# A change to a kernel

A Trainium2 kernel in Tile for eight cores. Each change is traced through the code before it is run; then its result is given, and at the end why.

## The inputs

From the reference program:

~~~python
D_MODEL = 1024
BATCH = 1
SEQ = 256
DEPTH = 2
N_MIXERS = 2
N_ATTN_LAYERS = (DEPTH + 1) // 2
N_HGRN_LAYERS = DEPTH // 2
DILATED_GROUPS = ((128, 1), (512, 4), (2048, 16))
N_GROUPS = len(DILATED_GROUPS)
ATTN_HEADS = 8
ATTN_HEAD_DIM = D_MODEL // ATTN_HEADS
ATTN_WIDTH = ATTN_HEADS * ATTN_HEAD_DIM
NUM_BUCKETS = 32
MAX_DISTANCE = 2048
HGRN_HEADS = 8
HGRN_KDIM = 128
HGRN_VDIM = D_MODEL // HGRN_HEADS
HGRN_FWD = HGRN_HEADS * HGRN_KDIM
HGRN_CHUNK = 64
FFN_HIDDEN = ((8 * D_MODEL // 3 + 255) // 256) * 256
RMS_EPS = 1e-6
kernel_name = "hybrid_dilated_attn_hgrn2_swiglu_adaln"
_drawn_inputs = setup_float32
def setup_float32(seed: int = 0) -> dict:
    key = jax.random.key(0)
    ks = jax.random.split(key, 20)
    f32 = jnp.float32
    def nrm(k, shape, fan_in, mult=1.0):
        return jax.random.normal(k, shape, f32) * (mult * fan_in ** -0.5)
    def gain(k, shape):
        return 1.0 + 0.05 * jax.random.normal(k, shape, f32)
    return {
        "x": jax.random.normal(ks[0], (BATCH, SEQ, D_MODEL), f32),
        "c": jax.random.normal(ks[1], (BATCH, D_MODEL), f32),
        "rel_bias": 0.5 * jax.random.normal(ks[2], (NUM_BUCKETS, N_GROUPS * ATTN_HEADS), f32),
        "ada_w": nrm(ks[3], (DEPTH, D_MODEL, 6 * D_MODEL), D_MODEL, 0.5),
        "ada_b": 0.02 * jax.random.normal(ks[4], (DEPTH, 6 * D_MODEL), f32),
        "norm_mix": gain(ks[5], (DEPTH, D_MODEL)),
        "norm_ffn": gain(ks[6], (DEPTH, D_MODEL)),
        "attn_w_qkv": nrm(ks[7], (N_ATTN_LAYERS, D_MODEL, N_GROUPS * 3 * ATTN_WIDTH), D_MODEL),
        "attn_w_out": nrm(ks[8], (N_ATTN_LAYERS, ATTN_WIDTH, D_MODEL), ATTN_WIDTH),
        "attn_q_gain": gain(ks[9], (N_ATTN_LAYERS, N_GROUPS, ATTN_HEAD_DIM)),
        "attn_k_gain": gain(ks[10], (N_ATTN_LAYERS, N_GROUPS, ATTN_HEAD_DIM)),
        "hgrn_w_in": nrm(ks[11], (N_HGRN_LAYERS, D_MODEL, 2 * HGRN_FWD + 2 * D_MODEL), D_MODEL),
        "hgrn_w_out": nrm(ks[12], (N_HGRN_LAYERS, D_MODEL, D_MODEL), D_MODEL),
        "hgrn_gnorm": gain(ks[13], (N_HGRN_LAYERS, HGRN_VDIM)),
        "hgrn_lower_bounds": jax.random.normal(ks[14], (DEPTH, HGRN_FWD), f32),
        "ffn_w1": nrm(ks[15], (DEPTH, D_MODEL, FFN_HIDDEN), D_MODEL),
        "ffn_w3": nrm(ks[16], (DEPTH, D_MODEL, FFN_HIDDEN), D_MODEL),
        "ffn_w2": nrm(ks[17], (DEPTH, FFN_HIDDEN, D_MODEL), FFN_HIDDEN),
    }
def setup_float32(seed=0):
    import zlib
    import numpy as np
    out = dict(_drawn_inputs(seed))
    spreads = {}
    factors = {'norm_mix': 4.039,
     'attn_q_gain': 8.0,
     'attn_k_gain': 8.0,
     'hgrn_gnorm': 5.375,
     'hgrn_lower_bounds': 3.429,
     'norm_ffn': 3.932}
    for name, (base, spread) in spreads.items():
        noise = np.random.default_rng([zlib.crc32(name.encode()), seed]).standard_normal(out[name].shape)
        drawn = base * np.exp(spread * noise) if base else spread * noise
        out[name] = __import__('jax').numpy.asarray(drawn.astype(out[name].dtype))
    for name, factor in factors.items():
        out[name] = (out[name] * factor).astype(out[name].dtype)
    return out
def setup_inputs():
    return {k: jnp.asarray(v).astype(jnp.bfloat16) for k, v in setup_float32(0).items()}
~~~

## The kernel

This version passes the check below. Parts that the changes do not touch are left out, as marked.

~~~python
import numpy as np
import concourse.bass as bass
from concourse import mybir
BF = mybir.dt.bfloat16
FH = mybir.dt.float16
F32 = mybir.dt.float32
ACT = mybir.ActivationFunctionType
ALU = mybir.AluOpType
AX = mybir.AxisListType
CORES = ("core_a", "core_b", "hbm")
EPS = 1e-6
def input_shard_spec():
    return {
        "norm_ffn": (None, CORES),
        "hgrn_lower_bounds": (None, CORES),
        "attn_w_out": (None, None, CORES),
        "hgrn_w_out": (None, None, CORES),
        "ffn_w1": (None, None, CORES),
        "ffn_w3": (None, None, CORES),
        "ffn_w2": (None, None, CORES),
    }
def t5_bucket(n):
    n = np.asarray(n, dtype=np.int64)
    large = 16 + (np.log(np.maximum(n, 1) / 16) / np.log(2048 / 16) * 16).astype(np.int64)
    return np.where(n < 16, n, np.minimum(large, 31)).astype(np.int32)
def bias_onehot():
    oh = np.zeros((33, 3, 384), np.float32)
    for g, (window, dil) in enumerate(((128, 1), (512, 4), (2048, 16))):
        steps = window // dil
        buckets = t5_bucket(np.arange(steps + 1) * dil)
        for y in range(384):
            d = 255 - y
            if d >= 0 and d % dil == 0 and d // dil <= steps:
                oh[buckets[d // dil], g, y] = 1.0
            else:
                oh[32, g, y] = 1.0
    return oh
def level_masks():
    m = np.zeros((128, 6, 32), np.float32)
    s = np.arange(128)[:, None] % 32
    t = np.arange(32)[None, :]
    m[:, 0, :] = s == t
    for l in range(1, 6):
        h = 1 << (l - 1)
        m[:, l, :] = (s // (2 * h) == t // (2 * h)) & (s % (2 * h) < h) & (t % (2 * h) >= h)
    return m
def kernel(tc, ins, outs):
# ... lines 48 to 50 left out
    PE, V, S, G, SP = nc.tensor, nc.vector, nc.scalar, nc.gpsimd, nc.sync
    out = outs[0]
    oh_c = nc.inline_tensor(bias_onehot().astype(bf), name="bias_onehot")
    mask_c = nc.inline_tensor(level_masks().astype(bf), name="level_masks")
    id_c = nc.inline_tensor(np.eye(128, dtype=np.float32).astype(bf), name="identity")
    from contextlib import ExitStack
    with ExitStack() as es:
# ... lines 58 to 60 left out
        dr = es.enter_context(tc.tile_pool(name="dr", bufs=1, space=bass.MemoryType.DRAM))
        tmp = es.enter_context(tc.sbuf_pool(name="tmp", bufs=2))
        def T(name, shape, dt=BF, tag=None):
            return sb.tile(shape, dt, name=name, **({"tag": tag} if tag else {}))
        def TT(name, shape, dt=BF):
            return tmp.tile(shape, dt, name=name, tag=name)
        def bank(shape, dt=F32):
            return ps.tile(shape, dt, name="bank", tag="bank")
        recv_m0a = T("recv_m0a", [128, 8, 2], F32)
        recv_m0b = T("recv_m0b", [128, 8, 4], F32)
        recv_m1a = T("recv_m1a", [128, 8, 2], F32)
# ... lines 72 to 87 left out
        def exchange(dst, src, mode="repeat", pattern="R p f -> S p R f", view=None):
            sem = sems[id(dst)]
            inc = cc.remote_dma_broadcast_einops(dst[:] if view is None else view, src, remote_sem=sem, **{mode: pattern})
            cc.wait_inc(sem, inc, acquire=[dst[:]])
# ... lines 92 to 106 left out
        S.dma_start(out=vc[:], in_=ins["c"][0].rearrange("(k p) -> k p", p=128))
        S.dma_start(out=ident[:], in_=id_c[:, :])
# ... lines 109 to 112 left out
        for k in range(0, 8, 4):
            SP.dma_start(out=w0a[:, k : k + 4], in_=asrc[0][:, k : k + 4, bass.ds(pid * 256, 256)])
        SP.dma_start(out=vb[:], in_=ins["ada_b"][0][bass.ds(pid * 256, 256)].rearrange("(k p) -> k p", p=128))
        wbank = psw.tile([128, 512], F32, name="wbank")
        def warm(n):
            for _ in range(n):
                PE.matmul(wbank[:], lhsT=wz[:, 0:128], rhs=wz[:], start=True, stop=True)
# ... lines 120 to 127 left out
        def load_wq(g, sections):
            step = 2 if g == 0 and sections == (0, 1) else 4
            for k in range(0, 8, step):
                for j in sections:
                    SP.dma_start(out=wq[:, g, k : k + step, j], in_=wsrc[g][:, k : k + step, j, bass.ds(pid * 128, 128)])
        load_wq(0, (0, 1))
        load_wq(1, (0, 1))
# ... lines 135 to 142 left out
        warm_act = T("warm_act", [1, 2], F32)
        S.activation(out=warm_act[:, 1:2], in_=mhalf[0:1, 0:1], func=ACT.Tanh)
        ident16 = T("ident16", [128, 128], FH)
        ident32 = T("ident32", [128, 128], F32)
        V.tensor_copy(ident16[:], ident[:])
        G.tensor_copy(ident32[:], ident[:])
        def transpose_rows(src, n):
            p = bank([128, n], BF)
            PE.transpose(p[:], src[0:n, :], ident[0:n, 0:n])
            return p
        def rsqrt_act(dst, src, n):
            t = TT(f"ms_ln{n}", [128, n], F32)
            S.activation(out=t[:], in_=src, func=ACT.Ln, bias=epsb[:])
            S.activation(out=dst, in_=t[:], func=ACT.Exp, scale=-0.5)
        def rsqrt_eps(dst, src, n=2):
            t = TT(f"ms_eps{n}", [128, n], F32)
            V.tensor_scalar(out=t[:], in0=src, scalar1=EPS, scalar2=None, op0=ALU.add)
            G.tensor_tensor(out=dst, in0=t[:], in1=mhalf[:, 0:n], op=ALU.pow)
        warm(3)
        p = transpose_rows(vc, 8)
        vct = T("vct", [128, 8], F32)
        V.tensor_scalar(out=vct[:], in0=p[:], scalar1=0.5, scalar2=None, op0=ALU.mult)
        tct = T("tct", [128, 8], F32)
        S.activation(out=tct[:], in_=vct[:], func=ACT.Tanh)
        cact = T("cact", [128, 8], FH)
        V.scalar_tensor_tensor(out=cact[:], in0=tct[:], scalar=1.0, in1=vct[:], op0=ALU.add, op1=ALU.mult)
        S.preload_act_table_set("natural_log_exp_and_others")
        def name_of(i):
            return i.ins.name if hasattr(i, "ins") else i.name
        def hold(load, until):
            dep = mybir.DependencyInfo(mybir.DependencyClass.Sync, mybir.DependencyReason.DATA)
            tc.add_manual_dep(load.ins, until, dep, reason="loads behind the exchange")
        def gemv(w, n):
            p = bank([128, n])
            for f in range(n):
                for k in range(8):
                    PE.matmul(p[:, f : f + 1], lhsT=w[:, k, f * 128 : (f + 1) * 128], rhs=cact[:, k : k + 1], start=k == 0, stop=k == 7)
            return p
        def send_mod(p, n, b, name, dst):
            m = T(name, [128, n], F32)
            i = V.tensor_tensor(out=m[:], in0=p[:], in1=b, op=ALU.add)
            exchange(dst, m[:])
            return i
        ssx = T("ssx", [128, 2], F32)
        junk = T("junk", [128, 1024])
        junk_v = T("junk_v", [128, 1024])
        S.activation(out=junk[:], in_=xt[:, 0], func=ACT.Square, scale=1.0 / 32, accum_out=ssx[:, 0:1])
        V.scalar_tensor_tensor(out=junk_v[:], in0=xt[:, 1], scalar=1.0 / 1024, in1=xt[:, 1], op0=ALU.mult, op1=ALU.mult, accum_out=ssx[:, 1:2])
        rsx = T("rsx", [128, 2], F32)
        rsqrt_act(rsx[:], ssx[:], 2)
        relo = T("relo", [33, 3])
        V.tensor_copy(relo[:], relb.rearrange("b (g h) -> b g h", g=3)[:, :, bass.ds(pid_v, 1)].squeeze(2))
        warm(8)
        p = transpose_rows(vb, 2)
        vbt = T("vbt", [128, 2], F32)
        V.tensor_copy(vbt[:], p[:])
        p = gemv(w0a, 2)
        send_mod(p, 2, vbt[:], "m0a", recv_m0a)
        rows = T("rows", [1, 3, 384])
        for g in range(3):
            prow = bank([1, 384])
            PE.matmul(prow[:], lhsT=relo[:, g : g + 1], rhs=oh[:, g], start=True, stop=True)
            S.copy(rows[:, g], prow[:])
        scratch = dr.tile([1, 3, 384], BF, name="scratch")
        SP.dma_start(out=scratch[:], in_=rows[:])
        load_wq(2, (0, 1))
        bias = T("bias", [128, 3, 256])
        sap = scratch[:]
        SP.dma_start(out=bias[:], in_=bass.AP(sap.tensor, sap.offset, [[1, 128], [384, 3], [1, 256]]))
        for g in range(3):
            load_wq(g, (2,))
# ... lines 214 to 223 left out
        V.tensor_copy(vet[:], p[:])
        warm(0)
        gains = T("gains", [128, 6], F32)
        V.tensor_scalar(out=gains[:, 0:3], in0=vet[:, 8:11], scalar1=128.0**-0.5, scalar2=None, op0=ALU.mult)
# ... lines 228 to 237 left out
        for r, src in vrows:
            SP.dma_start(out=vl[r : r + src.shape[0], :], in_=src)
        w0b = T("w0b", [128, 8, 512], tag="ada_b")
        for k in range(0, 8, 2):
            SP.dma_start(out=w0b[:, k : k + 2], in_=asrc[0][:, k : k + 2, bass.ds(pid * 512 + 2048, 512)])
        xo = T("xo", [128, 2, 128])
        V.tensor_copy(xo[:], xt[:, :, bass.ds(pid_v * 128, 128)])
        wo = [T("wo0", [128, 8, 128]), T("wo1", [128, 8, 128])]
        def load_wo(l, nm):
            first = None
            for k in range(0, 8, 2):
                i = SP.dma_start(out=wo[l][:, k : k + 2], in_=ins[nm][0].rearrange("(k p) n -> p k n", p=128)[:, k : k + 2])
                first = first or i
            return first
        load_wo(0, "attn_w_out")
        wf = [T(f"wf{l}", [128, 5632], tag="wq" if l else None) for l in range(2)]
        w1 = [t[:, 0:2816].rearrange("p (k n) -> p k n", k=8) for t in wf]
# ... lines 255 to 257 left out
        def up(w, k, j):
            if j == 2:
                return w[:, k, 256:352]
            return w[:, k, 0:256].rearrange("p (m two) -> p two m", two=2)[:, j]
        def load_up(l, step, which=(0, 1)):
            first = None
            for e in which:
                w, nm = ((w1, "ffn_w1"), (w3, "ffn_w3"))[e]
                for k in range(0, 8, step):
                    i = SP.dma_start(out=w[l][:, k : k + step], in_=ins[nm][l].rearrange("(k p) n -> p k n", p=128)[:, k : k + step])
                    first = first or i
            return first
        def load_down(l, part, half):
            r = slice(4 * half, 4 * half + 4)
            rows = ins["ffn_w2"][l].rearrange("(r q) n -> q r n", q=352)
            if part == 0:
                return SP.dma_start(out=wA[l][:, r], in_=rows[0:256, r].rearrange("(p j) r n -> p r j n", j=2))
            return SP.dma_start(out=wB[l][:, r], in_=rows[256:352, r])
        load_up(0, 1, (0,))
        w1a = T("w1a", [128, 8, 256], tag="ada_a")
        def load_w1a():
            for k in range(0, 8, 4):
                SP.dma_start(out=w1a[:, k : k + 4], in_=asrc[1][:, k : k + 4, bass.ds(pid * 256, 256)])
        wh = T("wh", [128, 8, 4, 128])
        hsrc = ins["hgrn_w_in"][0].rearrange("(k p) (s c) -> p k s c", p=128, s=4)
        masks = T("masks", [128, 6, 32])
        def load_wh(s, half, until=None):
            k = slice(4 * half, 4 * half + 4)
            i = SP.dma_start(out=wh[:, k, s], in_=hsrc[:, k, s, bass.ds(pid * 128, 128)])
            if until:
                hold(i, until)
        w1b = T("w1b", [128, 8, 512], tag="ada_b")
        def load_w1b():
            first = None
            for k in range(0, 8, 2):
                i = SP.dma_start(out=w1b[:, k : k + 2], in_=asrc[1][:, k : k + 2, bass.ds(pid * 512 + 2048, 512)])
                first = first or i
            return first
        mod0 = recv_m0a[:].rearrange("p r f -> p (r f)")
        a0 = T("a0", [128, 8], F32)
        V.scalar_tensor_tensor(out=a0[:], in0=mod0[:, 8:16], scalar=1.0, in1=vet[:, 0:8], op0=ALU.add, op1=ALU.mult)
        hT = T("hT", [128, 8, 256], FH, tag="th")
        for k in range(8):
            src = xnT[where[k][0]][:, where[k][1]]
            if k % 2:
                S.activation(out=hT[:, k], in_=src, func=ACT.Identity, scale=a0[:, k : k + 1], bias=mod0[:, k : k + 1])
            else:
                V.tensor_scalar(out=hT[:, k], in0=src, scalar1=a0[:, k : k + 1], scalar2=mod0[:, k : k + 1], op0=ALU.mult, op1=ALU.add)
# ... lines 306 to 315 left out
        def qk_mm(g, banks, ks=range(8)):
            for k in ks:
                for t in range(2):
                    PE.matmul(banks[t][:], lhsT=hT[:, k, t * 128 : (t + 1) * 128], rhs=wq[:, g, k, 0:2], start=k == 0, stop=k == 7)
        def v_mm(a, b, ts=(0, 1), ks=range(8)):
            for t in ts:
                for k in ks:
                    PE.matmul(vbank[t][:, a:b], lhsT=hT[:, k, t * 128 : (t + 1) * 128], rhs=wq[:, a:b, k, 2], start=k == 0, stop=k == 7)
        def qk_norm(g, banks):
# ... lines 325 to 327 left out
            for t in range(2):
                for j in range(2):
                    S.activation(out=junk[:, 0:128], in_=banks[t][:, j], func=ACT.Square, scale=128.0**-0.5, accum_out=st[:, t, j : j + 1])
            rsqrt_act(rq[:].rearrange("p t j -> p (t j)"), st[:].rearrange("p t j -> p (t j)"), 4)
            for j in range(2):
# ... lines 333 to 335 left out
                else:
                    S.mul(qn[:, 1, j], banks[1][:, j], rq[:, 1, j : j + 1])
            return qn
        flip = T("flip", [128, 128])
        V.tensor_copy(flip[:], bass.AP(ident[:].tensor, ident[:].offset + 127, [ident[:].ap[0], [-1, 128]]))
        def turn(g, qn):
# ... lines 342 to 349 left out
            else:
                S.mul(qTn[:], tp[0][:].rearrange("p t s -> p (t s)"), gains[:, g : g + 1])
            V.tensor_scalar(out=kTn[:], in0=tp[1][:].rearrange("p t s -> p (t s)"), scalar1=gains[:, 3 + g : 4 + g], scalar2=None, op0=ALU.mult)
            return qTn, kTn
        def bias_mm(g):
            s0 = sc0[:, g]
            s1 = sc1[0][:, g] if g < 2 else sc1[1][:]
            PE.matmul(s0, lhsT=flip[:], rhs=bias[:, g, 128:256], start=True, stop=False)
            PE.matmul(s1, lhsT=flip[:], rhs=bias[:, g], start=True, stop=False)
        def scores(g, qTn, kTn):
            s0 = sc0[:, g]
            s1 = sc1[0][:, g] if g < 2 else sc1[1][:]
            PE.matmul(s1, lhsT=qTn[:, 128:256], rhs=kTn[:], start=False, stop=True)
            PE.matmul(s0, lhsT=qTn[:, 0:128], rhs=kTn[:, 0:128], start=False, stop=True)
        nm = T("nm", [128, 4], F32)
        def pair():
            return [bank([128, 2, 128]), bank([128, 2, 128])]
# ... lines 367 to 383 left out
        V.tensor_reduce(out=nm[:, 2:3], in_=sc1[0][:].rearrange("p g s -> p (g s)"), axis=AX.X, op=ALU.max, negate=True)
# ... lines 385 to 397 left out
        pT1 = T("pT1", [128, 3, 2, 128], FH)
        oT = [[T(f"oT{l}{h}", [128, 128], FH) for h in range(2)] for l in range(2)]
        def inverse(t):
            V.reciprocal(rl[:, t : t + 1], ll[:, t : t + 1])
            V.tensor_scalar(out=dg[:, t], in0=ident[:], scalar1=rl[:, t : t + 1], scalar2=None, op0=ALU.mult)
        V.tensor_reduce(out=nm[:, 0:1], in_=sc0[:].rearrange("p g s -> p (g s)"), axis=AX.X, op=ALU.max, negate=True)
        S.activation(out=p0[:], in_=sc0[:], func=ACT.Exp, bias=nm[:, 0:1], accum_out=ll[:, 0:1])
        V.tensor_reduce(out=nm[:, 3:4], in_=sc1[1][:], axis=AX.X, op=ALU.max, negate=True)
        V.tensor_tensor(out=nm[:, 1:2], in0=nm[:, 2:3], in1=nm[:, 3:4], op=ALU.min)
        S.activation(out=p1[:, 0:2], in_=sc1[0][:], func=ACT.Exp, bias=nm[:, 1:2], accum_out=ll[:, 2:3])
        S.activation(out=p1[:, 2], in_=sc1[1][:], func=ACT.Exp, bias=nm[:, 1:2], accum_out=ll[:, 3:4])
        inverse(0)
        V.tensor_copy(vg[:, 0], vbank[0][:])
        S.copy(vg[:, 1], vbank[1][:])
        p = transpose_rows(vl, 16)
        vlt = T("vlt", [128, 16], F32)
        b = bank([128, 3, 128])
        for g in range(3):
            PE.matmul(b[:, g], lhsT=p0[:, g], rhs=dg[:, 0], start=True, stop=True)
        warm(2)
        V.tensor_copy(pT0[:], b[:])
        V.tensor_copy(vlt[:], p[:])
        V.tensor_tensor(out=ll[:, 1:2], in0=ll[:, 2:3], in1=ll[:, 3:4], op=ALU.add)
        op = bank([128, 128])
        for g in range(3):
            PE.matmul(op[:], lhsT=vg[:, 0, g], rhs=pT0[:, g], start=g == 0, stop=g == 2)
        V.tensor_copy(oT[0][0][:], op[:])
        exchange(recv_o[0][0], oT[0][0][:])
        inverse(1)
        gm = bank([128, 4])
        def gemv_part(p, w, fs):
            for f in fs:
                for k in range(8):
                    PE.matmul(p[:, f : f + 1], lhsT=w[:, k, f * 128 : (f + 1) * 128], rhs=cact[:, k : k + 1], start=k == 0, stop=k == 7)
        gemv_part(gm, w0b, (0, 1, 2, 3))
        send_mod(gm, 4, vlt[:, 6:10], "m0b", recv_m0b)
        for h in range(2):
            b = bank([128, 3, 128])
# ... lines 436 to 439 left out
            else:
                S.copy(pT1[:, :, h], b[:])
        p = bank([128, 256], BF)
        for t in range(2):
            PE.transpose(p[:, t * 128 : (t + 1) * 128], xo[:, t], ident[:])
        warm(2)
        xr = T("xr0", [128, 256], F32)
        V.tensor_copy(xr[:], p[:])
        op = bank([128, 128])
        for h in range(2):
            for g in range(3):
                PE.matmul(op[:], lhsT=vg[:, h, g], rhs=pT1[:, g, h], start=g + h == 0, stop=g + h == 3)
        i = V.tensor_copy(oT[0][1][:], op[:])
        exchange(recv_o[0][1], oT[0][1][:])
        hold(load_up(0, 1, (1,)), name_of(i))
        mo0 = T("mo0", [128, 4], F32)
        mo1 = T("mo1", [128, 6], F32)
        def pick(dst, src):
            V.tensor_copy(dst, src[:].rearrange("p r f -> p (r f)").rearrange("p (s r) -> p s r", r=8)[:, :, bass.ds(pid_v, 1)].squeeze(2))
        pick(mo0[:], recv_m0b)
        stages = [
            (mo0[:, 0:1], mo0[:, 2:3], mo0[:, 1:2], vlt[:, 0:1]),
            (mo0[:, 3:4], mo1[:, 1:2], mo1[:, 0:1], vlt[:, 2:3]),
            (mo1[:, 2:3], mo1[:, 4:5], mo1[:, 3:4], vlt[:, 1:2]),
        ]
        HALF = (slice(0, 128), slice(128, 256))
        paid = {}
        def prepare_x(i, xr):
            gate, sc, sh, gain = stages[i]
            a = T(f"a_{i}", [128, 2], F32)
            V.scalar_tensor_tensor(out=a[:, 0:1], in0=sc, scalar=1.0, in1=gain, op0=ALU.add, op1=ALU.mult)
            V.tensor_tensor(out=a[:, 1:2], in0=a[:, 0:1], in1=gate, op=ALU.mult)
            ax = T(f"ax{i}", [128, 256], F32, tag="ax")
            V.tensor_scalar(out=ax[:], in0=xr[:], scalar1=a[:, 0:1], scalar2=None, op0=ALU.mult)
            pay = [T(f"pay{i}{h}", [128, 128 if h else 130]) for h in range(2)]
            V.tensor_copy(pay[0][:, 128:130], sh.to_broadcast([128, 2]))
            xnew = T(f"xnew{i}", [128, 256], F32)
            return gate, a, ax, pay, xr, xnew
        def share_x(i, h, yp, prep):
            gate, a, ax, pay, xr, xnew = prep
            paid[i, h] = V.scalar_tensor_tensor(out=pay[h][:, 0:128], in0=yp, scalar=a[:, 1:2], in1=ax[:, HALF[h]], op0=ALU.mult, op1=ALU.add)
            exchange(recv_x[i][h], pay[h][:])
            V.scalar_tensor_tensor(out=xnew[:, HALF[h]], in0=yp, scalar=gate, in1=xr[:, HALF[h]], op0=ALU.mult, op1=ALU.add)
            sq = TT("sqx", [128, 128])
            S.activation(out=sq[:], in_=xnew[:, HALF[h]], func=ACT.Square)
            return sq
        def share_s(i, h, sq):
            sp = bank([128, 1])
            PE.matmul(sp[:], lhsT=sq[:], rhs=ones_c[:], start=True, stop=True)
            sr = T(f"sr{i}{h}", [128, 1], F32)
            totalled[i, h] = name_of(V.tensor_scalar(out=sr[:], in0=sp[:], scalar1=EPS / 8, scalar2=None, op0=ALU.add))
            exchange(recv_s[i][h], sr[:])
        arrived, totalled = {}, {}
        def rstd_diag(i, h):
            m = TT("rs_m", [128, 1], F32)
            ins_ = V.tensor_reduce(out=m[:], in_=recv_s[i][h][:].rearrange("p r t -> p t r"), axis=AX.X, op=ALU.add)
            arrived[i, h] = name_of(ins_)
            r = TT("rs_r", [128, 1], F32)
            G.tensor_tensor(out=r[:], in0=m[:], in1=mhalf[:, 0:1], op=ALU.pow)
            return r
        def rstd_spread(r):
            d = TT("rs_d", [128, 128], F32)
            S.mul(d[:], ident32[:], r[:])
            return d
        def rstd_row(d, p, rstd, h):
            PE.matmul(p[:, h], lhsT=ones32[:], rhs=d[:], start=True, stop=True)
            S.copy(rstd[:, h], p[:, h])
        def project(i, h, p, w):
            n = 128 if h else 129
            for k in range(8):
                PE.matmul(p[:, 0:n], lhsT=w[k], rhs=recv_x[i][h][:, k, 0:n], start=k == 0, stop=k == 7)
        def out_proj(l, h):
            p = bank([128, 128])
            for k in range(8):
                PE.matmul(p[:], lhsT=wo[l][:, k], rhs=recv_o[l][h][:, k], start=k == 0, stop=k == 7)
            return p
        def ffn(l, i, sq_b, early, mid, late, after):
# ... lines 517 to 521 left out
            def proj(h, j, which=(0, 1)):
                n = sizes[j]
                if (h, j) not in hs:
                    hs[h, j] = bank([128, 2, 128 if h else 130])
                for e in which:
                    w = (w1, w3)[e][l]
                    project(i, h, hs[h, j][:n, e], [up(w, k, j) for k in range(8)])
            def flush():
                if todo:
                    h, j, args = todo.pop()
                    i = V.scalar_tensor_tensor(out=u[h][j][:], **args)
                    exchange(recv_u[2 * l + h][j], u[h][j][:])
                    after(h, j, name_of(i))
            def gate_up(h, j):
                n = sizes[j]
                b = hs[h, j]
                t = TT("t13", [128, 2, 128], F32)
                s1 = TT("s1", [128, 128], F32)
                if h == 0:
                    V.tensor_copy(cc_[:n, j], b[:n, :, 128])
                V.tensor_tensor(out=t[:n], in0=b[:n, :, 0:128], in1=rstd[:n, h].unsqueeze(1).to_broadcast([n, 2, 128]), op=ALU.mult)
                S.activation(out=s1[:n], in_=t[:n, 0], func=ACT.Silu, bias=cc_[:n, j, 0:1])
                flush()
                todo.append((h, j, dict(in0=t[:n, 1], scalar=cc_[:n, j, 1:2], in1=s1[:n], op0=ALU.add, op1=ALU.mult)))
            rp = bank([128, 2, 128])
            if l == 0:
                proj(0, 0, (0,))
                share_s(i, 1, sq_b)
                d = rstd_spread(rstd_diag(i, 0))
                proj(0, 1, (0,))
                proj(0, 2, (0,))
                proj(0, 0, (1,))
                rstd_row(d, rp, rstd, 0)
                proj(0, 1, (1,))
            else:
                proj(0, 0, (0,))
                share_s(i, 1, sq_b)
                d = rstd_spread(rstd_diag(i, 0))
                proj(0, 0, (1,))
                proj(0, 1)
                rstd_row(d, rp, rstd, 0)
            r = rstd_diag(i, 1)
            gate_up(0, 0)
            d = rstd_spread(r)
            proj(0, 2, (1,) if l == 0 else (0, 1))
            gate_up(0, 1)
            proj(1, 0, (0,))
            rstd_row(d, rp, rstd, 1)
            proj(1, 0, (1,))
            gate_up(0, 2)
            early()
            proj(1, 1)
            gate_up(1, 0)
            proj(1, 2)
            gate_up(1, 1)
            mid()
            gate_up(1, 2)
            flush()
            late()
        def columns(l, y, t, j):
            n = sizes[j]
            for r in range(8):
                w, u = (wA[l][:, r, j] if j < 2 else wB[l][:, r]), recv_u[2 * l + t][j][:, r]
                PE.matmul(y[:], lhsT=u if l else w, rhs=w if l else u, start=j == r == 0, stop=j == 2 and r == 7)
        prep = prepare_x(0, xr)
        sq_a = share_x(0, 0, out_proj(0, 0)[:], prep)
        warm(3)
        y = out_proj(0, 1)
        share_s(0, 0, sq_a)
        sq = share_x(0, 1, y[:], prep)
        lb = T("lb", [128, 8], F32)
        V.tensor_tensor(out=lb[:, 0:1], in0=vlt[:, 4:5], in1=vlt[:, 5:6], op=ALU.max)
        V.tensor_scalar(out=lb[:, 1:3], in0=vlt[:, 4:6], scalar1=lb[:, 0:1], scalar2=None, op0=ALU.subtract)
        S.activation(out=lb[:, 3:5], in_=lb[:, 1:3], func=ACT.Exp)
        S.activation(out=warm_act[:, 1:2], in_=mhalf[0:1, 0:1], func=ACT.Silu)
        xr = prep[-1]
        G.memset(amf[:], 0.0)
        hold(load_down(0, 0, 0), name_of(paid[0, 1]))
        load_down(0, 0, 1)
        load_w1a()
        load_down(0, 1, 0)
        load_down(0, 1, 1)
        ya = [bank([128, 128])]
        def mid0():
            columns(0, ya[0], 0, 0)
        hb = T("hb", [128, 4], F32)
        def early0():
            V.tensor_tensor(out=lb[:, 5:6], in0=lb[:, 3:4], in1=lb[:, 4:5], op=ALU.add)
            V.reciprocal(lb[:, 6:7], lb[:, 5:6])
            V.tensor_tensor(out=hb[:, 0:1], in0=lb[:, 4:5], in1=lb[:, 6:7], op=ALU.mult)
            V.tensor_scalar(out=hb[:, 1:2], in0=hb[:, 0:1], scalar1=-0.5, scalar2=0.5, op0=ALU.mult, op1=ALU.add)
            V.tensor_tensor(out=hb[:, 2:3], in0=hb[:, 0:1], in1=hb[:, 1:2], op=ALU.add)
            V.tensor_scalar(out=hb[:, 3:4], in0=hb[:, 1:2], scalar1=-1.0, scalar2=None, op0=ALU.mult)
            p = bank([128, 2])
            gemv_part(p, w1a, (0, 1))
            send_mod(p, 2, vlt[:, 10:12], "m1a", recv_m1a)
        preps = []
        def late0():
            pick(mo1[:, 0:2], recv_m1a)
            preps.append(prepare_x(1, xr))
        def after0(h, j, op):
            for s, half in {(0, 1): ((1, 0), (1, 1)), (1, 0): ((0, 0),), (1, 1): ((0, 1),), (1, 2): ((2, 0),)}.get((h, j), ()):
                load_wh(s, half, op)
        ffn(0, 0, sq, early0, mid0, late0, after0)
        prep = preps[0]
        columns(0, ya[0], 0, 1)
        columns(0, ya[0], 0, 2)
        sq = share_x(1, 0, ya[0][:], prep)
        load_wh(2, 1, name_of(paid[1, 0]))
        ya.append(bank([128, 128]))
        columns(0, ya[1], 1, 0)
        columns(0, ya[1], 1, 1)
        share_s(1, 0, sq)
        warm(2)
        columns(0, ya[1], 1, 2)
        sq_b = share_x(1, 1, ya[1][:], prep)
        load_wh(3, 0, name_of(paid[1, 1]))
        xr = prep[-1]
        suf = T("suf", [128, 256], F32)
        th = T("th", [128, 4, 256], F32, tag="th")
        hc = T("hc", [128, 4], F32)
        kk = T("kk", [128, 256], F32)
        qq = T("qq", [128, 256], F32)
        pre = T("pre", [128, 256], F32)
        pb = [T(f"pb{l}", [128, 256 >> l], F32) for l in range(8)]
        tf = T("tf", [128, 256], F32)
        fb = T("fb", [128, 128], F32)
        hrstd = T("hrstd", [128, 2, 128], F32)
        rp = bank([128, 2, 128])
        fq = [bank([128, 2, 130]) for _ in range(2)]
        vg2 = [bank([128, 2, 130]) for _ in range(2)]
        def ph(s, h):
            return fq[h][:, s] if s < 2 else vg2[s - 2][:, h]
        def two(t):
            return t.rearrange("p (h s) -> p h s", h=2)
        def hproj(s, h):
            project(1, h, ph(s, h), [wh[:, k, s] for k in range(8)])
        def forget(h):
            c = HALF[h]
            if h:
                V.tensor_tensor(out=th[:, 1, c], in0=fb[:], in1=rp[:, 1], op=ALU.mult)
            else:
                V.tensor_tensor(out=th[:, 1, c], in0=ph(1, h)[:, 0:128], in1=hrstd[:, h], op=ALU.mult)
            S.activation(out=tf[:, c], in_=th[:, 1, c], func=ACT.Tanh, bias=hc[:, 1:2], scale=0.5)
            V.tensor_tensor(out=th[:, 0, c], in0=ph(0, h)[:, 0:128], in1=hrstd[:, h], op=ALU.mult)
            V.tensor_scalar(out=pb[0][:, c], in0=tf[:, c], scalar1=hb[:, 1:2], scalar2=hb[:, 2:3], op0=ALU.mult, op1=ALU.add)
            V.tensor_scalar(out=kk[:, c], in0=tf[:, c], scalar1=hb[:, 3:4], scalar2=hb[:, 1:2], op0=ALU.mult, op1=ALU.add)
        def query(h):
            c = HALF[h]
            S.activation(out=qq[:, c], in_=th[:, 0, c], func=ACT.Silu, bias=hc[:, 0:1])
        hproj(1, 0)
        d = rstd_spread(rstd_diag(1, 0))
        share_s(1, 1, sq_b)
        hproj(0, 0)
        rstd_row(d, rp, hrstd, 0)
        V.tensor_scalar(out=hc[:, 1:2], in0=ph(1, 0)[:, 128:129], scalar1=0.5, scalar2=None, op0=ALU.mult)
        V.tensor_copy(hc[:, 0:1], ph(0, 0)[:, 128:129])
        d = rstd_spread(rstd_diag(1, 1))
        forget(0)
        hproj(0, 1)
        hproj(1, 1)
        S.copy(fb[:], ph(1, 1)[:, 0:128])
        rstd_row(d, rp, hrstd, 1)
        query(0)
        hproj(2, 0)
        G.memset(suf[:], 1.0)
        load_wh(3, 1, totalled[1, 1])
        SP.dma_start(out=masks[:], in_=mask_c[:, :, :])
        load_w1b()
        load_wo(1, "hgrn_w_out")
        load_up(1, 2)
        load_down(1, 0, 0)
        load_down(1, 0, 1)
        forget(1)
        query(1)
        def values(s):
            V.tensor_copy(hc[:, s : s + 1], ph(s, 0)[:, 128:129])
            V.tensor_tensor(out=two(th[:, s]), in0=vg2[s - 2][:, :, 0:128], in1=hrstd[:], op=ALU.mult)
        S.copy(zq[0][:], qq[:])
        S.copy(zk[0][:], kk[:])
        hproj(2, 1)
        hproj(3, 0)
        hproj(3, 1)
        vT = T("vT", [128, 256])
        vh = T("vh", [128, 2, 128])
        sg = T("sg", [128, 256], F32)
        sgn = T("sgn", [128, 256], F32)
        def half(t, m, second):
            a = t[:]
            return bass.AP(a.tensor, a.offset + (m if second else 0), [a.ap[0], [2 * m, 128 // m], [1, m]])
        def spread(t, first, step, m):
            a = t[:]
            return bass.AP(a.tensor, a.offset + first, [a.ap[0], [step, 128 // m], [0, m]])
        cb = bank([128, 6, 2, 32])
        c6 = bank([128, 2, 128])
        def small(l):
            k = zk[l if l > 1 else 0]
            for t in range(2):
                for j in range(4):
                    c = slice(t * 128 + 32 * j, t * 128 + 32 * j + 32)
                    PE.matmul(cb[32 * j : 32 * j + 32, l, t], lhsT=k[:, c], rhs=zq[l][:, c], start=True, stop=True, skip_group_check=True)
        small(0)
        for l in range(1, 9):
# ... lines 725 to 728 left out
            if l < 8:
                cur = pre if l > 1 else pb[0]
                V.tensor_tensor(out=half(zq[l], m, True), in0=half(qq, m, True), in1=half(cur, m, True), op=ALU.mult)
                if l > 1:
                    (V if l > 5 else G).tensor_tensor(out=half(zk[l], m, False), in0=half(kk, m, False), in1=half(suf, m, False), op=ALU.mult)
                if l < 7:
                    V.tensor_tensor(out=half(pre, m, True), in0=half(cur, m, True), in1=spread(cur, m - 1, 2 * m, m), op=ALU.mult)
                if l == 1:
                    G.tensor_copy(half(pre, m, False), half(pb[0], m, False))
                nxt = spread(pb[l - 1], 1, 2, m)
                if l == 1:
                    G.tensor_copy(half(suf, m, False), nxt)
                elif l < 7:
                    G.tensor_tensor(out=half(suf, m, False), in0=half(suf, m, False), in1=nxt, op=ALU.mult)
                else:
                    G.tensor_tensor(out=suf[:, 0:64], in0=suf[:, 0:64], in1=pb[6][:, 1:2].to_broadcast([128, 64]), op=ALU.mult)
            if l == 1:
                values(2)
                S.activation(out=vT[:], in_=th[:, 2], func=ACT.Identity, bias=hc[:, 2:3])
            if l == 3:
                p = bank([128, 2, 128], BF)
                for t in range(2):
                    PE.transpose(p[:, t], vT[:, t * 128 : (t + 1) * 128], ident[:])
                S.copy(vh[:], p[:])
            if l < 6:
                small(l)
            if l == 5:
                values(3)
                S.activation(out=sg[:], in_=th[:, 3], func=ACT.Silu, bias=hc[:, 3:4])
                S.mul(sgn[:], sg[:], vlt[:, 3:4])
                m1b = gemv(w1b, 4)
            if l == 6:
                warm(1)
            if l == 6:
                for t in range(2):
                    for j in (0, 2):
                        c = t * 128 + 32 * j
                        PE.matmul(c6[32 * j : 32 * j + 32, t, 0:32], lhsT=zk[6][:, c : c + 32], rhs=zq[6][:, c + 32 : c + 64], start=True, stop=True, skip_group_check=True)
                for j in (0, 2):
                    S.copy(amf[32 * j : 32 * j + 32, :, 32 * (j + 1) : 32 * (j + 2)], c6[32 * j : 32 * j + 32, :, 0:32])
                cm = T("cm", [128, 2, 32, 6], F32)
                V.tensor_tensor(out=cm[:].rearrange("p t s l -> p l t s"), in0=cb[:], in1=masks[:].unsqueeze(2).to_broadcast([128, 6, 2, 32]), op=ALU.mult)
            if l == 7:
                c7 = bank([128, 2, 64])
                for t in range(2):
                    PE.matmul(c7[0:64, t], lhsT=zk[7][:, t * 128 : t * 128 + 64], rhs=zq[7][:, t * 128 + 64 : t * 128 + 128], start=True, stop=True)
                S.copy(amf[0:64, :, 64:128], c7[0:64])
                cs = T("cs", [128, 2, 32], F32)
                V.tensor_reduce(out=cs[:], in_=cm[:], axis=AX.X, op=ALU.add)
                V.tensor_tensor(out=half(pre, m, True), in0=half(pre, m, True), in1=spread(pre, m - 1, 2 * m, m), op=ALU.mult)
                for j in range(4):
                    (G.tensor_copy if j % 2 else S.copy)(amf[32 * j : 32 * j + 32, :, 32 * j : 32 * j + 32], cs[32 * j : 32 * j + 32])
                send_mod(m1b, 4, vlt[:, 12:16], "m1b", recv_m1b)
            if l == 8:
                V.tensor_tensor(out=zk[l][:, 0:128], in0=kk[:, 0:128], in1=suf[:, 0:128], op=ALU.mult)
                V.tensor_tensor(out=zq[l][:, 128:256], in0=qq[:, 128:256], in1=pre[:, 128:256], op=ALU.mult)
        warm(1)
        op = [bank([128, 128]), bank([128, 128])]
        b = bank([128, 128])
        aoff = T("aoff", [128, 128])
        ost = T("ost", [128, 2], F32)
        orr = T("orr", [128, 2], F32)
        on = T("on", [128, 2, 128], FH)
        def square(t):
            S.activation(out=junk[:, 0:128], in_=op[t][:], func=ACT.Square, scale=128.0**-0.5, accum_out=ost[:, t : t + 1])
            rsqrt_eps(orr[:, t : t + 1], ost[:, t : t + 1], 1)
        def give(t):
            V.tensor_scalar(out=on[:, t], in0=op[t][:], scalar1=orr[:, t : t + 1], scalar2=None, op0=ALU.mult)
            p = bank([128, 128], FH)
            PE.transpose(p[:], on[:, t], ident16[:])
            V.tensor_tensor(out=oT[1][t][:], in0=p[:], in1=sgn[:, HALF[t]], op=ALU.mult)
            exchange(recv_o[1][t], oT[1][t][:])
        PE.matmul(op[0][:], lhsT=amf[:, 0], rhs=vh[:, 0], start=True, stop=True)
        PE.matmul(b[:], lhsT=zk[8][:, 0:128], rhs=zq[8][:, 128:256], start=True, stop=True)
        warm(1)
        V.tensor_copy(aoff[:], b[:])
        square(0)
        PE.matmul(op[1][:], lhsT=amf[:, 1], rhs=vh[:, 1], start=True, stop=False)
        PE.matmul(op[1][:], lhsT=aoff[:], rhs=vh[:, 0], start=False, stop=True)
        square(1)
        warm(2)
        give(0)
        warm(2)
        give(1)
        warm(3)
        pick(mo1[:, 2:6], recv_m1b)
        prep = prepare_x(2, xr)
        dgate = T("dgate", [128, 128], F32)
        V.tensor_scalar(out=dgate[:], in0=ident32[:], scalar1=mo1[:, 5:6], scalar2=None, op0=ALU.mult)
        sq_a = share_x(2, 0, out_proj(1, 0)[:], prep)
        y = out_proj(1, 1)
        warm(2)
        share_s(2, 0, sq_a)
        warm(2)
        sq = share_x(2, 1, y[:], prep)
        xr = prep[-1]
        x_hi = T("x_hi", [128, 256])
        x_lo = T("x_lo", [128, 256])
        V.tensor_copy(x_hi[:], xr[:])
        V.tensor_tensor(out=x_lo[:], in0=xr[:], in1=x_hi[:], op=ALU.subtract)
        gate_row = T("gate_row", [128, 128], F32)
        x_rows = T("x_rows", [128, 2, 128], F32)
        yb = []
        def mid1():
            hold(load_down(1, 1, 0), totalled[2, 1])
            load_down(1, 1, 1)
            p = bank([128, 2, 128])
            for t in range(2):
                PE.matmul(p[:, t], lhsT=x_hi[:, HALF[t]], rhs=ident[:], start=True, stop=False)
                PE.matmul(p[:, t], lhsT=x_lo[:, HALF[t]], rhs=ident[:], start=False, stop=True)
            g = bank([128, 128])
            PE.matmul(g[:], lhsT=ones32[:], rhs=dgate[:], start=True, stop=True)
            yb.append(bank([128, 128]))
            columns(1, yb[0], 0, 0)
            return p, g
        def late1():
            S.copy(x_rows[:], pg[0][0][:])
            S.copy(gate_row[:], pg[0][1][:])
        pg = []
        ffn(1, 2, sq, lambda: None, lambda: pg.append(mid1()), late1, lambda h, j, op: None)
        yb.append(bank([128, 128]))
        fin = [T(f"fin{t}", [128, 128]) for t in range(2)]
        scaled = [T(f"scaled{t}", [128, 128], F32) for t in range(2)]
        def finish(t):
            V.tensor_tensor(out=scaled[t][:], in0=yb[t][:], in1=gate_row[:], op=ALU.mult)
            V.tensor_tensor(out=fin[t][:], in0=scaled[t][:], in1=x_rows[:, t], op=ALU.add)
            exchange(recv_f[t], fin[t][:], pattern="R p f -> S p (R f)")
            SP.dma_start(out=out[0][t * 128 : (t + 1) * 128], in_=recv_f[t][:])
        columns(1, yb[0], 0, 1)
        columns(1, yb[0], 0, 2)
# ... lines 859 to 863 left out
~~~

## The check

Each version is built for the chip and then run in the instruction-level simulator with its race detector on. The run must end, and the outputs must be finite and agree with the reference within bounds. A version can fail by a data race, a semaphore race, a deadlock, NaN or inf, wrong values, a read of memory that it has not written, or a refusal by the build. The simulator fills memory that was never written with NaN and refuses most reads of bytes that still belong to an earlier tile. Tile gives a tile its slot at its first write; tiles of one tag take their slots in the order in which the code first writes them, while other ready work may be reordered; a deadlock over slots is found when the kernel is built.

## Change 1, to the kernel above

~~~diff
--- before.py
+++ after.py
@@ -469,6 +469,9 @@
             a = T(f"a_{i}", [128, 2], F32)
             V.scalar_tensor_tensor(out=a[:, 0:1], in0=sc, scalar=1.0, in1=gain, op0=ALU.add, op1=ALU.mult)
             V.tensor_tensor(out=a[:, 1:2], in0=a[:, 0:1], in1=gate, op=ALU.mult)
+            return i, a, xr
+        def prepare_pay(i, a, xr):
+            gate, sc, sh, gain = stages[i]
             ax = T(f"ax{i}", [128, 256], F32, tag="ax")
             V.tensor_scalar(out=ax[:], in0=xr[:], scalar1=a[:, 0:1], scalar2=None, op0=ALU.mult)
             pay = [T(f"pay{i}{h}", [128, 128 if h else 130]) for h in range(2)]
@@ -576,14 +579,14 @@
             gate_up(1, 1)
             mid()
             gate_up(1, 2)
+            late()
             flush()
-            late()
         def columns(l, y, t, j):
             n = sizes[j]
             for r in range(8):
                 w, u = (wA[l][:, r, j] if j < 2 else wB[l][:, r]), recv_u[2 * l + t][j][:, r]
                 PE.matmul(y[:], lhsT=u if l else w, rhs=w if l else u, start=j == r == 0, stop=j == 2 and r == 7)
-        prep = prepare_x(0, xr)
+        prep = prepare_pay(*prepare_x(0, xr))
         sq_a = share_x(0, 0, out_proj(0, 0)[:], prep)
         warm(3)
         y = out_proj(0, 1)
@@ -604,6 +607,9 @@
         ya = [bank([128, 128])]
         def mid0():
             columns(0, ya[0], 0, 0)
+            pick(mo1[:, 0:2], recv_m1a)
+            preps.append(prepare_x(1, xr))
+        preps = []
         hb = T("hb", [128, 4], F32)
         def early0():
             V.tensor_tensor(out=lb[:, 5:6], in0=lb[:, 3:4], in1=lb[:, 4:5], op=ALU.add)
@@ -614,20 +620,15 @@
             V.tensor_scalar(out=hb[:, 3:4], in0=hb[:, 1:2], scalar1=-1.0, scalar2=None, op0=ALU.mult)
             p = bank([128, 2])
             gemv_part(p, w1a, (0, 1))
-            send_mod(p, 2, vlt[:, 10:12], "m1a", recv_m1a)
-        preps = []
+            load_wh(1, 0, name_of(send_mod(p, 2, vlt[:, 10:12], "m1a", recv_m1a)))
         def late0():
-            pick(mo1[:, 0:2], recv_m1a)
-            preps.append(prepare_x(1, xr))
-        def after0(h, j, op):
-            for s, half in {(0, 1): ((1, 0), (1, 1)), (1, 0): ((0, 0),), (1, 1): ((0, 1),), (1, 2): ((2, 0),)}.get((h, j), ()):
-                load_wh(s, half, op)
-        ffn(0, 0, sq, early0, mid0, late0, after0)
+            preps[0] = prepare_pay(*preps[0])
+        ffn(0, 0, sq, early0, mid0, late0, lambda h, j, op: None)
         prep = preps[0]
         columns(0, ya[0], 0, 1)
         columns(0, ya[0], 0, 2)
         sq = share_x(1, 0, ya[0][:], prep)
-        load_wh(2, 1, name_of(paid[1, 0]))
+        load_wh(1, 1, name_of(paid[1, 0]))
         ya.append(bank([128, 128]))
         columns(0, ya[1], 1, 0)
         columns(0, ya[1], 1, 1)
@@ -635,7 +636,7 @@
         warm(2)
         columns(0, ya[1], 1, 2)
         sq_b = share_x(1, 1, ya[1][:], prep)
-        load_wh(3, 0, name_of(paid[1, 1]))
+        load_wh(0, 0, name_of(paid[1, 1]))
         xr = prep[-1]
         suf = T("suf", [128, 256], F32)
         th = T("th", [128, 4, 256], F32, tag="th")
@@ -663,45 +664,50 @@
             else:
                 V.tensor_tensor(out=th[:, 1, c], in0=ph(1, h)[:, 0:128], in1=hrstd[:, h], op=ALU.mult)
             S.activation(out=tf[:, c], in_=th[:, 1, c], func=ACT.Tanh, bias=hc[:, 1:2], scale=0.5)
-            V.tensor_tensor(out=th[:, 0, c], in0=ph(0, h)[:, 0:128], in1=hrstd[:, h], op=ALU.mult)
             V.tensor_scalar(out=pb[0][:, c], in0=tf[:, c], scalar1=hb[:, 1:2], scalar2=hb[:, 2:3], op0=ALU.mult, op1=ALU.add)
+        def keys(h):
+            c = HALF[h]
             V.tensor_scalar(out=kk[:, c], in0=tf[:, c], scalar1=hb[:, 3:4], scalar2=hb[:, 1:2], op0=ALU.mult, op1=ALU.add)
         def query(h):
             c = HALF[h]
+            V.tensor_tensor(out=th[:, 0, c], in0=ph(0, h)[:, 0:128], in1=hrstd[:, h], op=ALU.mult)
             S.activation(out=qq[:, c], in_=th[:, 0, c], func=ACT.Silu, bias=hc[:, 0:1])
         hproj(1, 0)
         d = rstd_spread(rstd_diag(1, 0))
         share_s(1, 1, sq_b)
-        hproj(0, 0)
         rstd_row(d, rp, hrstd, 0)
         V.tensor_scalar(out=hc[:, 1:2], in0=ph(1, 0)[:, 128:129], scalar1=0.5, scalar2=None, op0=ALU.mult)
+        hproj(1, 1)
+        forget(0)
+        S.copy(fb[:], ph(1, 1)[:, 0:128])
+        d = rstd_spread(rstd_diag(1, 1))
+        keys(0)
+        warm(2)
+        rstd_row(d, rp, hrstd, 1)
+        hproj(0, 0)
+        hproj(0, 1)
+        forget(1)
         V.tensor_copy(hc[:, 0:1], ph(0, 0)[:, 128:129])
-        d = rstd_spread(rstd_diag(1, 1))
-        forget(0)
-        hproj(0, 1)
-        hproj(1, 1)
-        S.copy(fb[:], ph(1, 1)[:, 0:128])
-        rstd_row(d, rp, hrstd, 1)
         query(0)
+        query(1)
+        keys(1)
         hproj(2, 0)
+        hproj(2, 1)
         G.memset(suf[:], 1.0)
-        load_wh(3, 1, totalled[1, 1])
+        load_wh(0, 1, totalled[1, 1])
+        load_wh(2, 0)
+        load_wh(2, 1)
+        load_w1b()
+        load_wh(3, 0)
+        load_wh(3, 1)
         SP.dma_start(out=masks[:], in_=mask_c[:, :, :])
-        load_w1b()
         load_wo(1, "hgrn_w_out")
         load_up(1, 2)
-        load_down(1, 0, 0)
-        load_down(1, 0, 1)
-        forget(1)
-        query(1)
         def values(s):
             V.tensor_copy(hc[:, s : s + 1], ph(s, 0)[:, 128:129])
             V.tensor_tensor(out=two(th[:, s]), in0=vg2[s - 2][:, :, 0:128], in1=hrstd[:], op=ALU.mult)
         S.copy(zq[0][:], qq[:])
         S.copy(zk[0][:], kk[:])
-        hproj(2, 1)
-        hproj(3, 0)
-        hproj(3, 1)
         vT = T("vT", [128, 256])
         vh = T("vh", [128, 2, 128])
         sg = T("sg", [128, 256], F32)
@@ -742,23 +748,21 @@
                     G.tensor_tensor(out=half(suf, m, False), in0=half(suf, m, False), in1=nxt, op=ALU.mult)
                 else:
                     G.tensor_tensor(out=suf[:, 0:64], in0=suf[:, 0:64], in1=pb[6][:, 1:2].to_broadcast([128, 64]), op=ALU.mult)
-            if l == 1:
+            if l == 2:
                 values(2)
                 S.activation(out=vT[:], in_=th[:, 2], func=ACT.Identity, bias=hc[:, 2:3])
-            if l == 3:
+            if l == 4:
                 p = bank([128, 2, 128], BF)
                 for t in range(2):
                     PE.transpose(p[:, t], vT[:, t * 128 : (t + 1) * 128], ident[:])
                 S.copy(vh[:], p[:])
             if l < 6:
                 small(l)
+            if l == 4:
+                m1b = gemv(w1b, 4)
             if l == 5:
-                values(3)
-                S.activation(out=sg[:], in_=th[:, 3], func=ACT.Silu, bias=hc[:, 3:4])
-                S.mul(sgn[:], sg[:], vlt[:, 3:4])
-                m1b = gemv(w1b, 4)
-            if l == 6:
-                warm(1)
+                hproj(3, 0)
+                hproj(3, 1)
             if l == 6:
                 for t in range(2):
                     for j in (0, 2):
@@ -792,27 +796,32 @@
         def square(t):
             S.activation(out=junk[:, 0:128], in_=op[t][:], func=ACT.Square, scale=128.0**-0.5, accum_out=ost[:, t : t + 1])
             rsqrt_eps(orr[:, t : t + 1], ost[:, t : t + 1], 1)
+        gave = []
         def give(t):
             V.tensor_scalar(out=on[:, t], in0=op[t][:], scalar1=orr[:, t : t + 1], scalar2=None, op0=ALU.mult)
             p = bank([128, 128], FH)
             PE.transpose(p[:], on[:, t], ident16[:])
-            V.tensor_tensor(out=oT[1][t][:], in0=p[:], in1=sgn[:, HALF[t]], op=ALU.mult)
+            gave.append(name_of(V.tensor_tensor(out=oT[1][t][:], in0=p[:], in1=sgn[:, HALF[t]], op=ALU.mult)))
             exchange(recv_o[1][t], oT[1][t][:])
         PE.matmul(op[0][:], lhsT=amf[:, 0], rhs=vh[:, 0], start=True, stop=True)
         PE.matmul(b[:], lhsT=zk[8][:, 0:128], rhs=zq[8][:, 128:256], start=True, stop=True)
         warm(1)
+        values(3)
         V.tensor_copy(aoff[:], b[:])
         square(0)
+        S.activation(out=sg[:], in_=th[:, 3], func=ACT.Silu, bias=hc[:, 3:4])
         PE.matmul(op[1][:], lhsT=amf[:, 1], rhs=vh[:, 1], start=True, stop=False)
         PE.matmul(op[1][:], lhsT=aoff[:], rhs=vh[:, 0], start=False, stop=True)
         square(1)
+        S.mul(sgn[:], sg[:], vlt[:, 3:4])
         warm(2)
         give(0)
         warm(2)
         give(1)
+        hold(load_down(1, 0, 0), gave[1])
         warm(3)
         pick(mo1[:, 2:6], recv_m1b)
-        prep = prepare_x(2, xr)
+        prep = prepare_pay(*prepare_x(2, xr))
         dgate = T("dgate", [128, 128], F32)
         V.tensor_scalar(out=dgate[:], in0=ident32[:], scalar1=mo1[:, 5:6], scalar2=None, op0=ALU.mult)
         sq_a = share_x(2, 0, out_proj(1, 0)[:], prep)
@@ -830,7 +839,8 @@
         x_rows = T("x_rows", [128, 2, 128], F32)
         yb = []
         def mid1():
-            hold(load_down(1, 1, 0), totalled[2, 1])
+            hold(load_down(1, 0, 1), totalled[2, 1])
+            load_down(1, 1, 0)
             load_down(1, 1, 1)
             p = bank([128, 2, 128])
             for t in range(2):
~~~

### Trace

1. The hunks in order.
 - `prepare_x` splits: it returns `i, a, xr`, and the new `prepare_pay` builds `ax`, `pay`, `xnew`.
 - `ffn`: `late()` moves ahead of the last `flush()`.
 - `prep` for stage 0 wraps both halves.
 - `mid0` gains `pick(mo1[:, 0:2], recv_m1a)` and `prepare_x(1, xr)`; `preps = []` moves after it.
 - `early0` now issues `load_wh(1, 0, ...)`; `late0` only runs `prepare_pay`; `after0` and its five `wh` loads go.
 - After `share_x(1, 0)` the load becomes `(1, 1)`; after `share_x(1, 1)` it becomes `(0, 0)`.
 - `forget` loses the key and query parts; the `hproj` order changes; the late load list becomes `(0,1)`, `(2,0)`, `(2,1)`, `w1b`, `(3,0)`, `(3,1)`, masks, wo, up.
 - In the level loop `values(2)` moves to l=2, the vT transpose and the `w1b` gemv to l=4, `hproj(3, *)` to l=5; a `warm(1)` goes.
 - `values(3)`, `sg` and `sgn` move into the output tail; `gave` is added; layer 1's `load_down` calls move to after `give(1)` and into `mid1`.

2. `prepare_x` and `prepare_pay`. `gate, sc, sh, gain = stages[i]` is read in both, so every name is bound: `ax` uses `a` and `xr`, `pay[0][:, 128:130]` uses `sh`, and the unchanged return gives `gate, a, ax, pay, xr, xnew`. `share_x` unpacks the same six. All three callers end with `prepare_pay(*...)`. Closed.

3. `late()` before `flush()`. After `gate_up(1, 2)`, `todo` holds (1,2). `late0` turns `preps[0]` from a triple into the six-tuple; `late1` copies `pg[0]`, filled by `mid`. Neither reads `u[1][2]` or `recv_u[..][2]`. The flush still precedes the `columns` calls outside `ffn`. `after` is now a no-op, so it needs no operation name. Closed.

4. `mid0` runs after `early0`, by the printed sequence `early()` ... `mid()` in `ffn`. `send_mod(..., recv_m1a)` in `early0` therefore precedes `pick(mo1[:, 0:2], recv_m1a)`, and the exchange carries `acquire=[dst[:]]`. `preps` is bound before `ffn` is called. `send_mod` returns `i`, so `name_of` has an operand. `stages[1]` needs mo0[:,3:4], mo1[:,0:2] and vlt, all written by then. Closed.

5. The `wh` loads, which lost their old places. `load_wh(s, half)` writes `wh[:, 4*half : 4*half+4, s]`. `hproj(s, h)` takes `[wh[:, k, s] for k in range(8)]`, so it needs both halves of section s. Code order of writers and readers after the change:
 - in `early0`: write (1,0)
 - after `share_x(1, 0)`: write (1,1)
 - after `share_x(1, 1)`: write (0,0)
 - `hproj(1, 0)`, `hproj(1, 1)`: read section 1, both halves written
 - `hproj(0, 0)`, `hproj(0, 1)`: read section 0, k = 0..7
 - `hproj(2, 0)`, `hproj(2, 1)`: read section 2, k = 0..7
 - `load_wh(0, 1, totalled[1, 1])`: write section 0, k = 4..7
 - `load_wh(2, 0)`, `load_wh(2, 1)`: write section 2
 - `load_wh(3, 0)`, `load_wh(3, 1)`: write section 3
 - l=5: `hproj(3, 0)`, `hproj(3, 1)`

6. Does another line write section 0, half 1, or section 2, before those reads? The removed `after0` table held (1,0), (1,1), (0,0), (0,1), (2,0); the old line after `share_x(1, 0)` held (2,1). The diff replaces these with (1,0), (1,1) and (0,0) only. `wh` carries no tag and is created once. The printed code and the added lines show no other `load_wh` call; the omitted parts of `ffn` receive no load callback, since `after` is now the no-op lambda.

7. Trips of `project(1, 0, ph(0, 0), ...)`: k=0..3 read `wh[:, 0..3, 0]`, loaded by (0,0). Trip k=4 reads `wh[:, 4, 0]`, which nothing has written; k=7 likewise. For `hproj(2, 0)` even k=0 reads unwritten bytes.

8. Could dependency tracking make the matmul wait for the later DMA? Dependencies are traced from the order in which instructions are created: a read before a write becomes write-after-read. So `load_wh(0, 1)` waits for the matmuls, the reverse of what the values need. The hold on `totalled[1, 1]` can only delay the load. No schedule respecting these edges supplies the weights in time.

9. Is this a deadlock? `totalled[1, 1]` comes from `share_s(1, 1, sq_b)`, issued before `hproj(0, 0)`; the matmuls need `recv_x[1]` and the already allocated `wh`. The load waits on both and neither waits on the load. There is no cycle. It is not a data race either, since the pair is ordered, wrongly. The slot exists because (1,0) was written first, so the untagged tile's remaining bytes are simply unwritten.

10. Consequence: the simulator fills those bytes with NaN. `ph(0, 0)` would carry NaN into `hc[:, 0:1]`, then `th[:, 0]`, `qq` and every `zq[l]`, and section 2 into `vT`. The first event is the matmul's read at k=4.

11. Remaining places. `hproj(3, *)` at l=5 follows both section-3 loads. `gemv(w1b, 4)` at l=4 follows `load_w1b()`. `masks` is loaded before `cm` at l=6. `forget(1)` reads `fb` and `rp[:, 1]` after the copy and `rstd_row`. `keys(1)` follows `forget(1)`, which writes `tf`. `vh` is written at l=4, before the output matmuls.

12. Banks: `vg2[1]` now stays live until `values(3)`. That read depends only on `hproj(3, *)` and `hrstd`, not on `op` or `b`, so an `op` waiting for a slot could still be served. The pool's bank count is left out; no cycle shows in the printed lines.

13. `sg` and `sgn` are written before `give(0)` reads `sgn`. In layer 1, `load_down(1, 0, 0)` and `(1, 0, 1)` both precede `columns(1, yb[0], 0, 0)` in `mid1`, and `totalled[2, 1]` is set by `share_s` inside `ffn` before `mid`. Closed.

14. Weighing: one fault, certain on every schedule. `hproj(0, *)` and `hproj(2, *)` read parts of `wh` whose loads are written below them in the code. The forecast is a failure by a read of never-written memory at `hproj(0, 0)`, k=4 (or at a section-2 matmul if it is scheduled earlier). NaN is its downstream form, so E is the nearest alternative reading of the same event.

Verdict before the run: it reads memory that it has not written, or goes out of bounds (chance of passing: 3 in 100).

### Result

The version read memory that it had not written, or went out of bounds.

~~~text
concourse.bass_interp.WorkerFailure: Worker process crashed during simulation: 1 (exit code 1), 3 (exit code 1), 4 (exit code 1), 5 (exit code 1), 7 (exit code 1), 8 (exit code 1)
Worker 1 raised RuntimeError: Attempt to read data for sbuf tensor wh_350 (id: 86) accessed memory that's uninitialized
(The other workers' errors are in this exception's `raised`, and on stderr.)
~~~

## Trying a fix

Steps 5 to 8 found it: the uninitialized read of `wh_350` (id 86) that worker 1 raised is `hproj(0, 0)`, or section 2, traced ahead of its loads. The three loads must precede those readers, and `load_wh(0, 1, totalled[1, 1])` must follow `share_s(1, 1, sq_b)`, which sets `totalled[1, 1]`.

~~~diff
--- before.py
+++ after.py
@@ -676,4 +676,7 @@
         d = rstd_spread(rstd_diag(1, 0))
         share_s(1, 1, sq_b)
+        load_wh(0, 1, totalled[1, 1])
+        load_wh(2, 0)
+        load_wh(2, 1)
         rstd_row(d, rp, hrstd, 0)
         V.tensor_scalar(out=hc[:, 1:2], in0=ph(1, 0)[:, 128:129], scalar1=0.5, scalar2=None, op0=ALU.mult)
@@ -695,7 +698,4 @@
         hproj(2, 1)
         G.memset(suf[:], 1.0)
-        load_wh(0, 1, totalled[1, 1])
-        load_wh(2, 0)
-        load_wh(2, 1)
         load_w1b()
         load_wh(3, 0)
~~~

Both halves of sections 0 and 2 are now written before their first readers in the code, so the matmuls wait for the loads. The hold names an operation already created, which needs none of these loads, so no cycle arises. No tile or bank is added. The remaining risk is a fault that the first one hid: the moved layer 1 `load_down` calls, whose tags stand in left-out lines. Chance of passing: 85 in 100.

The patched version passed the check.

The pass confirms that the missing writes above the `wh` readers were the whole failure, and that the later slots of `vg2[1]` and the moved `load_down` calls build and run. The patched version was not run on a chip. The patch cures the fault: the matmuls now wait for the weights they need, the hold on `totalled[1, 1]` stays, and no part of the change is given up.

## Why change 1 failed

Tile takes dependencies from the order in which the code issues accesses, so a load issued below its matmul is ordered after it, as step 8 says. Before the change both halves of section 0 were loaded in `after0`. Section 2 was loaded in `after0` and after `share_x(1, 0)`, so `hproj(2, 0)` could stand above the late load list. A chip would be harmed too: the matmuls would multiply whatever SBUF held instead of the weights.

The trace in hindsight. Step 5 decided it, by listing the `wh` writers and readers in code order; step 8 gave the reason why no wait could help. Step 9's finding that no deadlock precedes the read agrees with the run, which reached simulation. Step 12 left the PSUM bank count open, because the pool line is left out; the patched version keeps the same late `values(3)`, so that doubt is settled for the build and the simulator. Step 6 rested partly on left-out lines of `ffn`, and the message bears it out. The trace named no second fault, and the patched version showed none.

To carry over. When a change reorders weight loads and the matmuls that use them in Tile, list for each slice its writer and its first reader in code order: a load issued below its reader is ordered after it, and a hold can only delay it further.
